# A change to a kernel

A Trainium2 kernel in raw Bass. Each change is traced through the code before it is run; then its result is given, and at the end why.

## The inputs

From the reference program:

~~~python
D_MODEL = 1024
BATCH = 1
SEQ = 512
DEPTH = 1
MEM_LEN = 256
MLA_HEADS = 8
MLA_Q_RANK = 384
MLA_KV_RANK = 128
MLA_NOPE = 64
MLA_ROPE = 32
MLA_V = 64
Q_BLOCK = 128
RET_HEADS = 4
RET_DK = 64
RET_DV = 128
RET_CHUNK = 128
X_HEADS = 4
X_DH = 128
N_BRANCH = 3
PEER_HEADS = 8
PEER_N_KEYS = 128
PEER_N_EXPERTS = PEER_N_KEYS * PEER_N_KEYS
PEER_TOPK = 16
PEER_DQ = 256
PEER_DHALF = PEER_DQ // 2
PEER_TOKEN_BLOCK = 128
ROPE_BASE = 10000.0
EPS = 1e-6
IN_SPLITS = (MLA_Q_RANK, MLA_KV_RANK, MLA_ROPE,
             RET_HEADS * RET_DK, RET_HEADS * RET_DK, RET_HEADS * RET_DV, RET_HEADS * RET_DV,
             X_HEADS * X_DH, N_BRANCH * D_MODEL)
IN_COLS = sum(IN_SPLITS)
kernel_name = "hybrid_mla_retention_memxattn_peer"
~~~

The reference program's inputs, by name, type and shape:

~~~text
x: float32 [1, 512, 1024]
mem: float32 [1, 256, 1024]
positions: int32 [1, 512]
attn_norm_g: float32 [1, 1024]
w_in: float32 [1, 1024, 5664]
mla_q_norm_g: float32 [1, 384]
w_uq: float32 [1, 384, 768]
mla_kv_norm_g: float32 [1, 128]
w_ukv: float32 [1, 128, 1024]
mla_qn_g: float32 [1, 96]
mla_kn_g: float32 [1, 96]
w_o_mla: float32 [1, 512, 1024]
ret_gn_g: float32 [1, 4, 128]
w_o_ret: float32 [1, 512, 1024]
mem_norm_g: float32 [1, 1024]
w_mem_kv: float32 [1, 1024, 1024]
x_qn_g: float32 [1, 128]
x_kn_g: float32 [1, 128]
w_o_cross: float32 [1, 512, 1024]
w_out: float32 [1, 1024, 1024]
ffn_norm_g: float32 [1, 1024]
peer_w_q: float32 [1, 1024, 2048]
peer_keys: float32 [1, 8, 2, 128, 128]
peer_u: float32 [1, 16384, 1024]
peer_v: float32 [1, 16384, 1024]
~~~

## The kernel

This version passes the check below. Parts that the changes do not touch are left out, as marked.

~~~python
from contextlib import ExitStack
import numpy as np
import concourse.bass as bass
from concourse import mybir
F32 = mybir.dt.float32
I32 = mybir.dt.int32
U32 = mybir.dt.uint32
ALU = mybir.AluOpType
ACT = mybir.ActivationFunctionType
AX = mybir.AxisListType
P = 128
D = 1024
S = 512
M = 256
T = S // P
KD = D // P
HA, NOPE, ROPE, VD = 8, 64, 32, 64
QK = NOPE + ROPE
QR, KVR = 384, 128
HR, RK, RV = 4, 64, 128
HX, XD = 4, 128
HP, NK, TOP = 8, 128, 16
EPS = 1e-6
SPLITS = (QR, KVR, ROPE, HR * RK, HR * RK, HR * RV, HR * RV, HX * XD, 3 * D)
OFF = [sum(SPLITS[:i]) for i in range(len(SPLITS))]
(C_Q, C_KV, C_KR, R_Q, R_K, R_V, R_G, X_Q, GATES) = OFF
COLS = sum(SPLITS)
CHUNKS = 12
CW = COLS // CHUNKS
EARLY = 6
LATE = ((CHUNKS - 2, 1), (CHUNKS - 2, 2), (CHUNKS - 2, 3), (CHUNKS - 1, 1), (CHUNKS - 1, 2), (CHUNKS - 1, 3))
UNITS = [(c, t) for c in range(EARLY, CHUNKS) for t in range(T) if (c, t) not in LATE] + list(LATE)
FIRST_LATE = len(UNITS) - len(LATE)
SLOT = KD * 512
NEG = -1e30
ATT_SCALE = QK ** -0.5
MEM_SCALE = XD ** -0.5
RING = 4
GAIN_LOADS, CONSTANT_LOADS = 5, 7
TWO_PI = 6.283185307179586
# ... lines 41 to 43 left out
PI_LOW = 3.1415925
ROUND = 12582912.0
GELU_A, GELU_B = 0.7978845608028654, 0.044715
K_ID = 0
K_DECAY = K_ID + P
K_XI = K_DECAY + HR * P
K_ZETA = K_XI + HR * P
K_IOTA = K_ZETA + HR
K_INV = K_IOTA + TOP
K_END = K_INV + 48
FRONT_USES = ([("cT", 4), ("xqT", 5), ("q0", 2), ("q1", 3), ("kv0", 2), ("kv1", 3),
# ... lines 55 to 62 left out
SETUP_USES = {2: EARLY, 3: EARLY, 4: EARLY, 5: EARLY, 6: 4, 7: 4}
BANK, ORDER, PER_BANK = {}, {}, {b: 0 for b in SETUP_USES}
# ... lines 65 to 67 left out
EVENTS = {"c_stats": 6, "c_rstd": 1, "c_normed": 6, "r_roped": 1, "kz": 1, "rg_tanh": 1,
          "qk_roped": 1, "ro_stats": 4, "ro_done": 1, "p_exp": HA, "gate_tanh": 3, "merged": 1, "mem_max": 2,
          "f_stats": 1, "f_rstd": 1, "xn_scaled": 1, "xn_done": 1, "best_sub": 1, "best_exp": 1, "handed": 1, "handed_rest": 1}
LAST_PRODUCT = ["kv1", "y0b", "y1b", "y2b", "ha", "hb", "pq0", "pq1", "pq2", "pq3"]
CHUNKS_PER_TILE = len(LAST_PRODUCT)
KEPT = HP - 2
DVE_LINKS = 150
PEER_LINKS = HP * 3
STEPS = (["stats", "latent_rstd", "latent_scale", "turn_latents", "turn_ret", "q_proj", "kv_proj", "ret_scores",
# ... lines 77 to 81 left out
         + ["top3", "choice3", "place3"])
STEP = {name: i for i, name in enumerate(STEPS)}
QUANTUM = 2
QUANTA = (HP - 1) * TOP // QUANTUM
WEIGHTS = [1.8 if i >= STEP["query1"] else 1.0 for i in range(len(STEPS))]
PLACE = [sum(WEIGHTS[:i]) / (sum(WEIGHTS) + 1) for i in range(len(STEPS))]
UNITS_AFTER = {"stats": 2, "latent_rstd": 1, "latent_scale": 1, "kv_proj": 1, "ret_scores": 1, "qk_stats": 1,
               "ret_out": 1, "qk_norm": 1, "qk_rope": 1, **{f"att{i}": 1 for i in range(HA - 1)}, "att_out": 1,
               "score3": 2, "top3": 4}
assert sum(UNITS_AFTER.values()) == len(UNITS)
def build(nc, a, out):
    with ExitStack() as ctx:
        def sb(name, shape, dt=F32):
            return ctx.enter_context(nc.sbuf_tensor(name, shape, dt))
        def sem(name):
            return ctx.enter_context(nc.semaphore(name))
        wring = sb("wring", [P, 2, SLOT])
        ub = sb("ub", [P, RING, D])
        vb = sb("vb", [P, RING, D])
        pa = sb("pa", [P, GATES])
# ... lines 102 to 109 left out
        work = sb("work", [P, 4096])
# ... lines 111 to 141 left out
        ps = [ctx.enter_context(nc.psum_tensor(f"bank{b}", [P, 512], F32)) for b in range(8)]
        proj = nc.dram_tensor("proj_scratch", (S, COLS), F32, kind="Internal").ap()
# ... lines 144 to 152 left out
        scores = work[:, 0:2048].rearrange("p (h n) -> p h n", n=NK)
        cand = work[:, 2048:4096].rearrange("p (h n) -> p h n", n=TOP * TOP)
        hot = work[:, 0:2048].rearrange("p (h k j) -> p h k j", k=TOP, j=TOP)
        kTh = kT[:, :].rearrange("p (h s) -> p h s", s=S)
        memT = kT[:, 0:KD * M].rearrange("p (k m) -> p k m", m=M)
        memN = kT[:, KD * M:KD * M + 2 * D].rearrange("p (m d) -> p m d", d=D)
        xT = ub[:, :, :].rearrange("p r d -> p (r d)").rearrange("p (k s) -> p k s", s=S)
        stage = vb[:, :, :].rearrange("p r d -> p (r d)")[:, 0:2 * T * CW].rearrange("p (b t n) -> p b t n", b=2, t=T)
        pqT, cT, res = ssb, oT, merged
        rqT, rkT = mT[0:RK, 0:HR, :], mT[0:RK, HR:2 * HR, :]
        inner = merged[:, 0:HR * P].rearrange("p (h n) -> p h n", n=P)
        rxT = merged[0:RK, HR * P:2 * HR * P].rearrange("p (h n) -> p h n", n=P)
        rstd_x, rstd_m, c_st, qk_st = small[:, 0:4], small[:, 4:6], small[:, 8:14], small[:, 16:32]
        ro_st, f_st, mem_st, l_att = small[:, 32:36], small[:, 36:37], small[:, 40:42], small[:, 48:56]
# ... lines 167 to 174 left out
        w_in = [sem("weights_in_0"), sem("weights_in_1")]
        full = {b: sem(f"psum_full_{b}") for b in SETUP_USES}
        drained = {b: sem(f"psum_drained_{b}") for b in SETUP_USES}
        ev = {n: sem("ev_" + n) for n in EVENTS}
        s_parked = [sem("stage_parked_0"), sem("stage_parked_1")]
        s_pa, s_gt, s_h, s_mask = sem("projection_in"), sem("gates_in"), sem("residual_in"), sem("mask_in")
        s_sums, s_rope = sem("setup_sums"), sem("setup_rope")
        s_rstd, s_angles, s_mem_g, s_mem_keys = sem("setup_rstd"), sem("setup_angles"), sem("setup_mem_gain"), sem("memory_keys")
        s_x_g, s_ready = sem("setup_x_gain"), sem("setup_ready")
        units_done, unit_drained = sem("gate_units_done"), [sem("gate_unit_drained_0"), sem("gate_unit_drained_1")]
        dve_chain, act_chain = sem("dve_chain"), sem("act_chain")
        peer_chain = sem("peer_chain")
        u_in = [sem(f"u_in_{r}") for r in range(RING)]
        v_in = [sem(f"v_in_{r}") for r in range(RING)]
        dots, gelu_in, gelu_tanh = sem("dots_done"), sem("gelu_in"), sem("gelu_tanh")
        s_wts, s_diag, v_used = sem("weights_ready"), sem("diag_ready"), sem("v_used")
        s_taken, s_out = sem("sum_taken"), sem("out_stored")
        FULL = {name: full[b] for name, b in BANK.items()}
        DRAINED = {name: drained[b] for name, b in BANK.items()}
        def bank_free(name, t):
            return DRAINED[name], SETUP_USES[BANK[name]] + t * PER_BANK[BANK[name]] + ORDER[name]
        def computed(name, t):
            return FULL[name], SETUP_USES[BANK[name]] + t * PER_BANK[BANK[name]] + ORDER[name] + 1
        def in_sbuf(name, t):
            return DRAINED[name], SETUP_USES[BANK[name]] + t * PER_BANK[BANK[name]] + ORDER[name] + 1
        def event(name, t, k=None):
            return ev[name], t * EVENTS[name] + (EVENTS[name] if k is None else k)
        def key_tiles(t):
            return 1 if isinstance(t, int) else T
        def units_before(c):
            return sum(1 for chunk, _ in UNITS[:FIRST_LATE] if chunk < c)
        block = ctx.enter_context(nc.Block())
        @block.sync
        def _(sp):
            def w_in_chunk(i, b):
                if isinstance(i, int):
                    sp.wait_ge(full[7], 2 * b + 1)
                else:
                    sp.wait_ge(full[5], 2 * i + b - 1)
                    sp.nop(nofuse=True)
                sp.dma_start(wring[:, b, 0:KD * CW].rearrange("p (k n) -> p k n", n=CW),
                             a["w_in"][2 * i + b] if isinstance(i, int) else
                             a["w_in"][bass.ds(2 * i + b, 1), :, :, :].rearrange("o p k n -> p (o k) n"))\
                    .then_inc(w_in[b], 16)
            def gate_chunk(c, late=False):
                if late:
                    sp.wait_ge(*computed(("pq2", "pq3")[c % 2], 0))
                elif c == EARLY:
                    sp.wait_ge(full[5], EARLY)
                elif c == EARLY + 1:
                    sp.wait_ge(*computed("kv1", 0))
                else:
                    sp.wait_ge(units_done, units_before(c - 1))
                b = c % 2 if late else (c + 1) % 2
                sp.dma_start(wring[:, b, 0:KD * CW].rearrange("p (k n) -> p k n", n=CW), a["w_in"][c])\
                    .then_inc(w_in[b], 16)
            def park(i, b):
                for t in range(T):
                    sp.wait_ge(drained[2 + t], 2 * i + b + 1)
                sp.nop(nofuse=True)
                sp.dma_start(proj[:, bass.ds((2 * i + b) * CW, CW)].rearrange("(t p) n -> p t n", p=P),
                             stage[:, b, :, :]).then_inc(s_parked[b], 16)
            def park_gates(c, late=False):
                n = len(UNITS) if late and c == CHUNKS - 1 else FIRST_LATE + len(LATE) // 2 if late else units_before(c + 1)
                sp.wait_ge(unit_drained[0], (n + 1) // 2)
                sp.wait_ge(unit_drained[1], n // 2)
                t0, t1 = (1, T) if late else (0, 1) if (c, 1) in LATE else (0, T)
                sp.dma_start(proj[t0 * P:t1 * P, c * CW:(c + 1) * CW].rearrange("(t p) n -> p t n", p=P),
                             stage[:, c % 2, t0:t1, :]).then_inc(s_parked[c % 2], 16)
            for k, (name, n) in enumerate((("attn_norm_g", KD), ("mem_norm_g", KD), ("mla_q_norm_g", 3),
                                           ("mla_kv_norm_g", 1), ("x_qn_g", 1))):
                at = (0, KD, 2 * KD, 2 * KD + 3, 2 * KD + 4)[k]
                sp.dma_start(gcols[:, at:at + n], a[name]).then_inc(s_gains, 16)
            sp.dma_start(memT, a["memT"].rearrange("(k p) m -> p k m", p=P)).then_inc(s_memT, 16)
            for b in range(2):
                sp.dma_start(wring[:, b, :].rearrange("p (k n) -> p k n", n=512),
                             a["w_mem_kv"].rearrange("o (k p) n -> p (o k) n", p=P)[:, :, b * 512:b * 512 + 512])\
                    .then_inc(w_in[b], 16)
                if b:
                    continue
# ... lines 255 to 257 left out
                for dst, name in ((grow[:, :], "ffn_norm_g"), (gnrow[:, :], "ret_gn_g"), (qkrow[:, 0, :], "mla_qn_g"),
                                  (qkrow[:, 1, :], "mla_kn_g"), (mkrow[:, :], "x_kn_g")):
                    src = a[name]
                    if name == "ret_gn_g":
                        src = src.rearrange("o h d -> o (h d)")
                    sp.dma_start(dst, src.broadcast_to((P, src.shape[1]))).then_inc(s_const, 16)
            sp.dma_start(hx[:, :, :], a["x"].rearrange("o (t p) d -> p (o t) d", p=P)).then_inc(s_x, 16)
            sp.dma_start(xT, a["xT"].rearrange("(k p) s -> p k s", p=P)).then_inc(s_xT, 16)
            w_in_chunk(0, 0)
            sp.dma_start(keysT[:, :, :], a["keysT"]).then_inc(s_keys, 16)
# ... lines 268 to 272 left out
            def chunk_sources():
                for name in ("w_o_mla", "w_o_ret", "w_o_cross"):
                    yield a[name].rearrange("o (k p) n -> p (o k) n", p=P), 1024, 4
                w_out = a["w_out"].rearrange("o (k p) n -> p (o k) n", p=P)
                for c in range(2):
                    yield w_out[:, :, c * 512:c * 512 + 512], 512, 8
                w_q = a["peer_w_q"].rearrange("o (k p) n -> p (o k) n", p=P)
                for c in range(4):
                    yield w_q[:, :, c * 512:c * 512 + 512], 512, 8
            def weights(t, c):
                b = c % 2
                if c >= 2:
                    sp.wait_ge(*computed(LAST_PRODUCT[c - 2], t))
                else:
                    sp.wait_ge(*computed(LAST_PRODUCT[c - 2], t - 1))
                sp.nop(nofuse=True)
                load_weights(c)
            def load_weights(c):
                b = c % 2
                if c == 0:
                    sp.dma_start(wring[:, b, 0:3 * HA * QK].rearrange("p (k n) -> p k n", n=HA * QK),
                                 a["w_uq"].rearrange("o (k p) n -> p (o k) n", p=P)).then_inc(w_in[b], 16)
                    sp.dma_start(wring[:, b, 2304:2304 + 1024], a["w_ukv"].rearrange("o p n -> (o p) n"))\
                        .then_inc(w_in[b], 16)
                else:
                    src, n, k = list(chunk_sources())[c - 1]
                    sp.dma_start(wring[:, b, :].rearrange("p (k n) -> p k n", n=n), src).then_inc(w_in[b], 16)
            def front(t):
                rows = bass.ds(t * P, P)
                sp.wait_ge(*event("ro_done", t - 1))
                sp.nop(nofuse=True)
                sp.dma_start(pa[:, :], proj[rows, 0:GATES]).then_inc(s_pa, 16)
                sp.wait_ge(*in_sbuf(f"s{HA - 1}", t - 1))
                sp.nop(nofuse=True)
                sp.dma_start(mask[:, :], a["mask"][rows, :]).then_inc(s_mask, 16)
                sp.wait_ge(*event("handed_rest", t - 1))
                sp.nop(nofuse=True)
                sp.dma_start(h_next, a["x"].rearrange("o s d -> (o s) d")[rows, :]).then_inc(s_h, 16)
                weights(t, 0)
                weights(t, 1)
                for br in range(3):
                    sp.wait_ge(*in_sbuf(f"y{(br - 1) % 3}b", t if br else t - 1))
                    sp.nop(nofuse=True)
                    sp.dma_start(gt[:, :], proj[rows, GATES + br * D:GATES + br * D + D]).then_inc(s_gt, 16)
                    weights(t, 2 + br)
                for c in range(5, CHUNKS_PER_TILE):
                    weights(t, c)
            def store(t):
                sp.wait_ge(s_taken, t + 2)
                sp.nop(nofuse=True)
                sp.dma_start(out.rearrange("o s d -> (o s) d")[bass.ds(t * P, P), :], res[:, :]).then_inc(s_out, 16)
                sp.wait_ge(s_out, 16 * (t + 1))
                sp.nop(nofuse=True)
            def first_front():
                sp.wait_ge(full[5], EARLY - 1)
                load_weights(0)
                park(EARLY // 2 - 1, 0)
                gate_chunk(EARLY)
                park(EARLY // 2 - 1, 1)
                sp.dma_start(mask[:, :], a["mask"][0:P, :]).then_inc(s_mask, 16)
                for b in range(2):
                    sp.wait_ge(s_parked[b], 16 * (EARLY // 2))
                sp.dma_start(pa[:, :], proj[0:P, 0:GATES]).then_inc(s_pa, 16)
                sp.wait_ge(s_ready, 1)
                sp.dma_start(h_next, a["x"][0, 0:P, :]).then_inc(s_h, 16)
                for c in range(EARLY + 1, CHUNKS):
                    gate_chunk(c)
                    park_gates(c - 1)
                sp.wait_ge(units_done, units_before(CHUNKS - 1))
                load_weights(1)
                for br in range(3):
                    for b in range(2):
                        sp.wait_ge(s_parked[b], 16 * (EARLY // 2 + br + 1))
                    if br:
                        sp.wait_ge(*in_sbuf(f"y{br - 1}b", 0))
                    sp.dma_start(gt[:, :], proj[0:P, GATES + br * D:GATES + br * D + D]).then_inc(s_gt, 16)
                    if br == 0:
                        park_gates(CHUNKS - 1)
                        sp.wait_ge(units_done, FIRST_LATE)
                        load_weights(2)
                    else:
                        weights(0, 2 + br)
                for c in range(5, CHUNKS_PER_TILE):
                    weights(0, c)
                for c in (CHUNKS - 2, CHUNKS - 1):
                    gate_chunk(c, late=True)
                for c in (CHUNKS - 2, CHUNKS - 1):
                    park_gates(c, late=True)
                for b in range(2):
                    sp.wait_ge(s_parked[b], 16 * (CHUNKS // 2 + 1))
            first_front()
            with sp.Fori(1, T) as t:
                front(t)
                store(t - 1)
            store(T - 1)
        @block.gpsimd
        def _(pool):
            def gather(dst, table, t, h, k, arrived, used):
                n = t * (HP * TOP) + h * TOP + k
                pool.wait_ge(used, n + 1)
                pool.nop(nofuse=True)
                pool.indirect_dma_start(dst[:, k % RING, :], None, table, bass.IndirectOffsetOnAxis(
                    ap=idx[:, h * TOP + k:h * TOP + k + 1], axis=0)).then_inc(arrived[k % RING], 16)
            def head(u=None, v=None):
                for k in range(TOP):
                    if u:
                        gather(ub, a["peer_u"], *u, k, u_in, dots)
                    if v:
                        gather(vb, a["peer_v"], *v, k, v_in, v_used)
            def heads(t):
                for h in range(1, HP):
                    if h == KEPT:
                        pool.wait_ge(*event("handed_rest", t))
                    head((t, h), (t, h - 1))
            pool.wait_ge(*event("handed", 0))
            pool.wait_ge(units_done, len(UNITS))
            head((0, 0))
            for b in range(2):
                pool.wait_ge(s_parked[b], 16 * (CHUNKS // 2 + 1))
            with pool.Fori(1, T) as t:
                heads(t - 1)
                pool.wait_ge(*event("handed", t))
                head((t, 0), (t - 1, HP - 1))
            heads(T - 1)
            head(v=(T - 1, HP - 1))
        @block.scalar
        def _(act):
            A = nc.scalar.activation
            def setup():
                act.wait_ge(s_memN, 16)
                for m in range(2):
                    if m:
                        act.wait_ge(s_sums, m)
                    A(merged[:, :], memN[:, m, :], ACT.Square, scale=D ** -0.5,
                      accum_out=rstd_m[:, m:m + 1]).then_inc(s_sums, 1)
                act.wait_ge(s_x, 16)
                for t in range(T):
                    act.wait_ge(s_sums, 2 + t)
                    A(merged[:, :], hx[:, t, :], ACT.Square, scale=D ** -0.5,
                      accum_out=rstd_x[:, t:t + 1]).then_inc(s_sums, 1)
                act.wait_ge(s_angles, 1)
                for i in range(2):
                    A(rope[:, :, i, :], work[:, 192 * (1 + i):192 * (2 + i)].rearrange("p (t n) -> p t n", n=48),
                      ACT.Sin).then_inc(s_rope, 1)
            def drain_projection(i):
                for b in range(2):
                    for t in (0, 2):
                        act.wait_ge(full[2 + t], 2 * i + b + 1)
                        if not isinstance(i, int):
                            act.wait_ge(s_parked[b], 16 * i)
                        A(stage[:, b, t, :], ps[2 + t][:, 0:CW], ACT.Copy, scale=rstd_x[:, t:t + 1])\
                            .then_inc(drained[2 + t], 1)
            def gate_unit(u):
                c, t = UNITS[u]
                if u % 2 and u < FIRST_LATE:
                    return
                act.wait_ge(units_done, u + 1)
                act.wait_ge(s_parked[c % 2], 16 * (c // 2 if u < FIRST_LATE else CHUNKS // 2))
                A(stage[:, c % 2, t, :], ps[u % 2][:, 0:CW], ACT.Copy, scale=rstd_x[:, t:t + 1])\
                    .then_inc(unit_drained[u % 2], 1)
            setup()
            act.wait_ge(s_rstd, 1)
            drain_projection(0)
            with act.Fori(1, EARLY // 2) as i:
                drain_projection(i)
            def gate_tanh(t, br):
                act.wait_ge(s_gt, 16 * (3 * t + br + 1))
                A(gt[:, :], gt[:, :], ACT.Tanh, scale=0.5).then_inc(ev["gate_tanh"], 1)
            def front(t):
                yield STEP["stats"]
# ... lines 443 to 445 left out
                for j, (at, n) in enumerate(parts):
                    A(tmp[:, junk[j]:junk[j] + n], pa[:, at:at + n], ACT.Square, scale=n ** -0.5,
                      accum_out=c_st[:, j:j + 1]).then_inc(ev["c_stats"], 1)
                A(rth[:, :], pa[:, R_G:R_G + 512], ACT.Tanh, scale=0.5).then_inc(ev["rg_tanh"], 1)
                yield STEP["latent_scale"]
                act.wait_ge(*event("c_rstd", t))
                for j, (at, n) in enumerate(parts):
                    A(pa[:, at:at + n], pa[:, at:at + n], ACT.Copy, scale=c_st[:, j:j + 1]).then_inc(ev["c_normed"], 1)
                yield STEP["turn_latents"]
                act.wait_ge(*computed("cT", t))
# ... lines 456 to 460 left out
                bank = ps[BANK["xqT"]]
                A(xqT[:, :, :], bank[:, :], ACT.Copy, scale=gcols[:, 2 * KD + 4:2 * KD + 5]).then_inc(DRAINED["xqT"], 1)
                yield STEP["ret_out"]
                act.wait_ge(*computed("ro", t))
# ... lines 465 to 498 left out
                act.wait_ge(*computed("roT", t))
                A(oT[:, :, :], ps[BANK["roT"]][:, :], ACT.Copy, scale=0.5).then_inc(DRAINED["roT"], 1)
                gate_tanh(t, 1)
                yield STEP["mem_probs"]
                for h in range(HX):
                    act.wait_ge(*event("mem_max", t, h // 2 + 1))
                    ins = A(ssb[:, h // 2, (h % 2) * M:(h % 2) * M + M], ps[6 + h // 2][:, (h % 2) * M:(h % 2) * M + M],
                            ACT.Exp, scale=MEM_SCALE, bias=mmax[:, h:h + 1], accum_out=l_mem[:, h:h + 1])
# ... lines 507 to 523 left out
                act.wait_ge(*in_sbuf("hb", t))
                A(tmp[:, :], h_next, ACT.Square, scale=D ** -0.5, accum_out=f_st).then_inc(ev["f_stats"], 1)
                yield STEP["xn"]
                act.wait_ge(*event("f_rstd", t))
                A(xn_next, h_next, ACT.Copy, scale=f_st).then_inc(ev["xn_scaled"], 1)
                yield STEP["turn_xn"]
                for i in range(2):
                    act.wait_ge(*computed(f"xT{i}", t))
                    nc.scalar.copy(mT[:, 4 * i:4 * i + 4, :], ps[BANK[f"xT{i}"]][:, :]).then_inc(DRAINED[f"xT{i}"], 1)
                for c in range(4):
                    yield STEP[f"query_end{c}"]
# ... lines 535 to 539 left out
                yield STEP["choice3"]
                act.wait_ge(*event("best_sub", t))
                A(besub, besub, ACT.Exp).then_inc(ev["best_exp"], 1)
            def peer_tanh(t, h):
                act.wait_ge(gelu_in, t * HP + h + 1)
                A(acts[:, 2, :], acts[:, 2, :], ACT.Tanh, scale=GELU_A).then_inc(gelu_tanh, 1)
            def peer(u, v, k0):
                for k in range(k0, k0 + QUANTUM):
                    if v:
                        t, h = v
                        n = t * (HP * TOP) + h * TOP + k
                        if k == 0:
                            act.wait_ge(s_wts, t * HP + h + 1)
                        act.wait_ge(v_used, n + 1)
                        A(diag[:, k % RING, :], ident, ACT.Copy, scale=wts[:, h % 2, k:k + 1]).then_inc(s_diag, 1)
                if u and k0 + QUANTUM == TOP:
                    peer_tanh(*u)
            weave(front, peer, gate_unit, act)
        @block.tensor
        def _(pe):
            mm, tr = nc.tensor.matmul, nc.tensor.transpose
            def project(i, b):
                pe.wait_ge(w_in[b], 16 * (i + 2))
                w = wring[:, b, 0:KD * CW].rearrange("p (k n) -> p k n", n=CW)
                for t in range(T):
                    if b or not isinstance(i, int):
                        pe.wait_ge(drained[2 + t], 2 * i + b)
                    for k in range(KD):
                        ins = mm(ps[2 + t][:, 0:CW], xT[:, k, t * P:(t + 1) * P], w[:, k, :],
                                 start=(k == 0), stop=(k == KD - 1))
                    ins.then_inc(full[2 + t], 1)
            def gate_unit(u):
                c, t = UNITS[u]
                if u < FIRST_LATE:
                    b, loads = (c + 1) % 2, c // 2 + (4 if c % 2 else 2)
                else:
                    b, loads = c % 2, 1 + CHUNKS // 2 + 5 + (2 if c % 2 == 0 else 1)
                pe.wait_ge(w_in[b], 16 * loads)
                if u >= 2:
                    pe.wait_ge(unit_drained[u % 2], u // 2)
                w = wring[:, b, 0:KD * CW].rearrange("p (k n) -> p k n", n=CW)
                for k in range(KD):
                    ins = mm(ps[u % 2][:, 0:CW], xT[:, k, t * P:(t + 1) * P], w[:, k, :],
                             start=(k == 0), stop=(k == KD - 1))
                ins.then_inc(units_done, 1)
                if u == len(UNITS) - 1:
                    pe.wait_ge(unit_drained[0], len(UNITS) // 2)
                    pe.wait_ge(unit_drained[1], len(UNITS) // 2)
            def memory_product(j):
                c, m = divmod(j, 2)
                pe.wait_ge(w_in[c], 16)
                if j >= 2:
                    pe.wait_ge(drained[6 + j % 2], 2)
                w = wring[:, c, :].rearrange("p (k n) -> p k n", n=512)
                for k in range(KD):
                    ins = mm(ps[6 + j % 2][:, :], memT[:, k, m * P:(m + 1) * P], w[:, k, :],
                             start=(k == 0), stop=(k == KD - 1))
                ins.then_inc(full[6 + j % 2], 1)
            def memory_turn(j):
                pe.wait_ge(s_mem_keys, j + 1)
                for h in range(2):
                    ins = tr(ps[6 + j % 2][:, h * P:(h + 1) * P], tmp[:, 256 * j + h * XD:256 * j + (h + 1) * XD], ident)
                ins.then_inc(full[6 + j % 2], 1)
# ... lines 603 to 618 left out
                project(i, 1)
            def weights(t, c):
                b = c % 2
                if c == 0 and isinstance(t, int):
                    pe.wait_ge(w_in[b], 16 * (1 + EARLY // 2 + 2))
                else:
                    setup_loads = 1 + CHUNKS // 2 + (0 if isinstance(t, int) else 1)
                    pe.wait_ge(w_in[b], 16 * (setup_loads + (2 if b == 0 else 1) + t * (6 if b == 0 else 5) + c // 2))
                return wring[:, b, :]
            def turn(bank, src, n, rows=P):
                for j in range(n):
                    ins = tr(bank[0:rows, j * P:(j + 1) * P], src(j), ident)
                return ins
            def branch_out(t, c, names, src):
                pe.wait_ge(*in_sbuf(src, t))
                w = weights(t, c).rearrange("p (k n) -> p k n", n=1024)
                for i, name in enumerate(names):
                    pe.wait_ge(*bank_free(name, t))
                    bank = ps[BANK[name]]
                    for k in range(4):
                        ins = mm(bank[:, :], oT[:, k, :], w[:, k, i * 512:i * 512 + 512], start=(k == 0), stop=(k == 3))
                    ins.then_inc(FULL[name], 1)
            def front(t):
                yield STEP["turn_latents"]
                pe.wait_ge(*event("c_normed", t))
                pe.wait_ge(*bank_free("cT", t))
                turn(ps[BANK["cT"]], lambda j: pa[:, C_Q + j * P:C_Q + (j + 1) * P], 4).then_inc(FULL["cT"], 1)
                pe.wait_ge(*bank_free("xqT", t))
                turn(ps[BANK["xqT"]], lambda j: pa[:, X_Q + j * P:X_Q + (j + 1) * P], 4).then_inc(FULL["xqT"], 1)
                yield STEP["turn_ret"]
                pe.wait_ge(*event("r_roped", t))
                for name, at in (("rqT", R_Q), ("rkT", R_K)):
                    pe.wait_ge(*bank_free(name, t))
                    pe.nop(nofuse=True)
                    turn(ps[BANK[name]], lambda j: pa[:, at + j * RK:at + (j + 1) * RK], 4, RK).then_inc(FULL[name], 1)
                yield STEP["q_proj"]
                pe.wait_ge(*in_sbuf("cT", t))
# ... lines 656 to 682 left out
                ins.then_inc(FULL["ro"], 1)
                pe.wait_ge(*event("kz", t))
                pe.wait_ge(*bank_free("rinc", t))
                for h in range(HR):
# ... lines 687 to 689 left out
                for step, names in (("turn_q", ("qT0", "qT1")), ("turn_k", ("kT0", "kT1"))):
                    yield STEP[step]
                    pe.wait_ge(*event("qk_roped", t))
                    for name in names:
                        at = ("qT0", "qT1", "kT0", "kT1").index(name)
                        pe.wait_ge(*bank_free(name, t))
                        turn(ps[BANK[name]], lambda j: qk[:, 4 * at + j, :], 4, QK).then_inc(FULL[name], 1)
                for step in range(HA + 3):
                    yield STEP[f"att{step}"]
# ... lines 699 to 805 left out
            def peer(u, v, k0):
                if not v:
                    return
                t, h = v
                if h == 0 and k0 == 0:
                    pe.wait_ge(s_taken, t + 1)
                for k in range(k0, k0 + QUANTUM):
                    n = t * (HP * TOP) + h * TOP + k
                    pe.wait_ge(s_diag, n + 1)
                    pe.wait_ge(v_in[k % RING], 16 * (t * (HP * TOP // RING) + h * (TOP // RING) + k // RING + 1))
                    for i in range(2):
                        ins = mm(ps[i][:, :], diag[:, k % RING, :], vb[:, k % RING, i * 512:i * 512 + 512],
                                 start=(h == 0 and k == 0), stop=(h == HP - 1 and k == TOP - 1))
                    ins.then_inc(v_used, 1)
            weave(front, peer, gate_unit, pe)
        @block.vector
        def _(dve):
            V = nc.vector
            def make_link(chain, base):
                state_ = {"n": 0}
                def link(ins, hold=False):
                    state_["n"] += 1
                    ins.then_inc(chain, 1)
                    dve.wait_ge(chain, base + state_["n"])
                    if hold:
                        dve.nop(nofuse=True)
                return link, state_
            def rsqrt(link, x, n):
                y, s = nwt[:, 0:n], nwt[:, 16:16 + n]
                link(V.tensor_scalar(x, x, EPS, None, ALU.add))
                link(V.tensor_scalar(y.bitcast(U32), x.bitcast(U32), 1, None, ALU.logical_shift_right))
                link(V.tensor_scalar(y.bitcast(I32), y.bitcast(I32), -1.0, 1597463007.0, ALU.mult, ALU.add))
                for _ in range(3):
                    link(V.scalar_tensor_tensor(out=s, in0=y, scalar=-0.5, in1=y, op0=ALU.mult, op1=ALU.mult))
                    link(V.tensor_tensor(s, s, x, ALU.mult))
                    link(V.scalar_tensor_tensor(out=y, in0=s, scalar=1.5, in1=y, op0=ALU.add, op1=ALU.mult))
                return y
# ... lines 843 to 857 left out
            def memory_keys(j):
# ... lines 859 to 865 left out
                sqk = kz[:, :, :].rearrange("p h n -> p (h n)").rearrange("p (h n) -> p h n", n=XD)
                V.tensor_scalar(keys, kv[:, :, 0:XD], rstd_m[:, m:m + 1], None, ALU.mult).then_inc(drained[bank], 1)
                dve.wait_ge(drained[bank], use + 1)
                link(V.tensor_tensor(sqk, keys, keys, ALU.mult))
# ... lines 870 to 875 left out
            def memory_keys_out(j):
                c, m = divmod(j, 2)
                bank, use = 6 + j % 2, 2 * (j // 2)
                dve.wait_ge(full[bank], use + 2)
                V.tensor_copy(mkT[:, 2 * c:2 * c + 2, m * P:(m + 1) * P],
                              ps[bank][:, 0:256].rearrange("p (h n) -> p h n", n=P)).then_inc(drained[bank], 1)
# ... lines 882 to 899 left out
            def drain_projection(i, b):
                for t in (1, 3):
                    if not isinstance(i, int):
                        dve.wait_ge(s_parked[b], 16 * i)
                    dve.wait_ge(full[2 + t], 2 * i + b + 1)
                    V.tensor_scalar(stage[:, b, t, :], ps[2 + t][:, 0:CW], rstd_x[:, t:t + 1], None, ALU.mult)\
                        .then_inc(drained[2 + t], 1)
            def gate_unit(u):
                c, t = UNITS[u]
                if u % 2 == 0 or u >= FIRST_LATE:
                    return
                dve.wait_ge(units_done, u + 1)
                dve.wait_ge(s_parked[c % 2], 16 * (c // 2))
                V.tensor_scalar(stage[:, c % 2, t, :], ps[1][:, 0:CW], rstd_x[:, t:t + 1], None, ALU.mult)\
                    .then_inc(unit_drained[1], 1)
            dve.wait_ge(s_gains, 16 * GAIN_LOADS)
            dve.wait_ge(s_memT, 16)
            for k in range(KD):
                ins = V.tensor_scalar(memT[:, k, :], memT[:, k, :], gcols[:, KD + k:KD + k + 1], None, ALU.mult)
            ins.then_inc(s_mem_g, 1)
# ... lines 920 to 936 left out
            y = rsqrt(link, rstd_x, T)
            V.tensor_copy(rstd_x, y).then_inc(s_rstd, 1)
            dve.wait_ge(s_rstd, 1)
            angles()
# ... lines 941 to 943 left out
            with dve.Fori(1, EARLY // 2) as i:
                drain_projection(i, 0)
                drain_projection(i, 1)
            dve.wait_ge(s_rope, 2)
            V.memset(kT[:, :], 0.0).then_inc(s_ready, 1)
            setup_links = _n["n"]
# ... lines 950 to 1012 left out
            def spread(x, heads, n):
                return x.rearrange("p (h o) -> p h o", o=1).broadcast_to((P, heads, n))
            def front(t):
# ... lines 1016 to 1083 left out
                V.tensor_tensor(flat, flat, rth[:, :], ALU.mult).then_inc(ev["ro_done"], 1)
# ... lines 1085 to 1136 left out
                for c in range(4):
# ... lines 1138 to 1143 left out
                    place(link, t, c)
                dve.wait_ge(*event("best_exp", t))
                link(V.tensor_reduce(gsum, besub, AX.X, ALU.add))
                link(V.reciprocal(gsum, gsum))
# ... lines 1148 to 1151 left out
            def handoff(t):
                V.tensor_copy(idx[:, 0:KEPT * TOP], idxn[:, 0:KEPT * TOP])
                V.tensor_copy(gate[:, :], gaten[:, :])
                V.tensor_copy(xn_cur, xn_next).then_inc(ev["handed"], 1)
                dve.wait_ge(*event("handed", t))
            def handoff_rest(t):
                V.tensor_copy(idx[:, KEPT * TOP:], idxn[:, KEPT * TOP:])
                V.tensor_copy(h_cur, h_next).then_inc(ev["handed_rest"], 1)
                dve.wait_ge(*event("handed_rest", t))
            def peer(u, v, k0):
                if not u:
                    return
                t, h = u
                for k in range(k0, k0 + QUANTUM):
                    dve.wait_ge(u_in[k % RING], 16 * (t * (HP * TOP // RING) + h * (TOP // RING) + k // RING + 1))
                    V.tensor_tensor_reduce(out=ub[:, k % RING, :], in0=ub[:, k % RING, :], in1=xn_cur, scale=1.0,
                                           scalar=0.0, op0=ALU.mult, op1=ALU.add, accum_out=acts[:, 0, k:k + 1])\
                        .then_inc(dots, 1)
                if k0 + QUANTUM < TOP:
                    return
                link, n = make_link(peer_chain, t * PEER_LINKS + h * 3)
                dve.wait_ge(dots, RING + t * (HP * TOP) + (h + 1) * TOP)
                x, c = acts[:, 0, :], acts[:, 1, :]
                link(V.tensor_tensor(c, x, x, ALU.mult))
                link(V.tensor_scalar(c, c, GELU_B, 1.0, ALU.mult, ALU.add))
                V.tensor_tensor(acts[:, 2, :], c, x, ALU.mult).then_inc(gelu_in, 1)
                link(V.tensor_tensor(acts[:, 3, :], x, gate[:, h * TOP:(h + 1) * TOP], ALU.mult))
                dve.wait_ge(gelu_tanh, t * HP + h + 1)
                V.scalar_tensor_tensor(out=wts[:, h % 2, :], in0=acts[:, 2, :], scalar=1.0, in1=acts[:, 3, :],
                                       op0=ALU.add, op1=ALU.mult).then_inc(s_wts, 1)
            def finish(t):
                dve.wait_ge(v_used, RING + (t + 1) * HP * TOP)
                if isinstance(t, int):
                    dve.wait_ge(s_out, 16 * t)
                for i in range(2):
                    ins = V.tensor_tensor(res[:, i * 512:i * 512 + 512], ps[i][:, :], h_cur[:, i * 512:i * 512 + 512], ALU.add)
                ins.then_inc(s_taken, 1)
                dve.wait_ge(s_taken, t + 2)
            weave(front, peer, gate_unit, dve, handoff, handoff_rest, finish)
_LG = np.log(1.0 - 2.0 ** (-5.0 - np.arange(HR, dtype=np.float32))).astype(np.float32)
CHUNK_DECAY = [float(x) for x in np.exp(_LG * np.float32(P))]
def weave(front, peer, gate_unit, eng, handoff=None, handoff_rest=None, finish=None):
    steps, unit = front(0), 0
# ... lines 1195 to 1198 left out
        for _ in range(UNITS_AFTER.get(name, 0)):
            gate_unit(unit)
            unit += 1
    if handoff:
        handoff(0)
        handoff_rest(0)
    for k in range(0, TOP, QUANTUM):
        peer((0, 0), None, k)
    with eng.Fori(1, T) as t:
        steps = front(t)
        reached = next(steps)
        for q in range(QUANTA):
            h, k = divmod(q * QUANTUM, TOP)
# ... lines 1212 to 1228 left out
_DIRECT = ["x", "mem", "ffn_norm_g", "ret_gn_g", "mla_qn_g", "mla_kn_g", "x_kn_g", "w_uq", "w_ukv", "w_o_mla", "w_o_ret", "w_o_cross", "w_out",
           "w_mem_kv", "peer_w_q"]
def kernel(**inputs):
# ... lines 1232 to 1253 left out
    for at, d in ((K_INV, ROPE), (K_INV + ROPE // 2, RK)):
# ... lines 1255 to 1259 left out
    for name, arr in laid.items():
        arr = np.ascontiguousarray(arr)
        arrays["in_" + name] = arr
        aps[name] = nc.dram_tensor("in_" + name, arr.shape, mybir.dt.from_np(arr.dtype), kind="ExternalInput").ap()
    out = nc.dram_tensor("out_0", (1, S, D), F32, kind="ExternalOutput").ap()
# ... lines 1265 to 1268 left out
~~~

## The check

Each version is built for the chip and then run in the instruction-level simulator with its race detector on. The run must end, and the outputs must be finite and agree with the reference within bounds. A version can fail by a data race, a semaphore race, a deadlock, NaN or inf, wrong values, a read of memory that it has not written, or a refusal by the build. The simulator fills memory that was never written with NaN and refuses most reads of bytes that still belong to an earlier tile.

## Change 1, to the kernel above

~~~diff
--- before.py
+++ after.py
@@ -28,9 +28,10 @@
 CHUNKS = 12
 CW = COLS // CHUNKS
 EARLY = 6
-LATE = ((CHUNKS - 2, 1), (CHUNKS - 2, 2), (CHUNKS - 2, 3), (CHUNKS - 1, 1), (CHUNKS - 1, 2), (CHUNKS - 1, 3))
-UNITS = [(c, t) for c in range(EARLY, CHUNKS) for t in range(T) if (c, t) not in LATE] + list(LATE)
-FIRST_LATE = len(UNITS) - len(LATE)
+NEEDED = [(c, t) for c in range(EARLY, CHUNKS) for t in range(T if c < EARLY + 2 else 1)]
+LATE = [(c, t) for c in (CHUNKS - 2, CHUNKS - 1) for t in range(1, T)]
+FINAL = [(c, t) for c in (CHUNKS - 4, CHUNKS - 3) for t in range(1, T)]
+UNITS = NEEDED + LATE + FINAL
 SLOT = KD * 512
 NEG = -1e30
 ATT_SCALE = QK ** -0.5
@@ -85,10 +86,9 @@
 QUANTA = (HP - 1) * TOP // QUANTUM
 WEIGHTS = [1.8 if i >= STEP["query1"] else 1.0 for i in range(len(STEPS))]
 PLACE = [sum(WEIGHTS[:i]) / (sum(WEIGHTS) + 1) for i in range(len(STEPS))]
-UNITS_AFTER = {"stats": 2, "latent_rstd": 1, "latent_scale": 1, "kv_proj": 1, "ret_scores": 1, "qk_stats": 1,
-               "ret_out": 1, "qk_norm": 1, "qk_rope": 1, **{f"att{i}": 1 for i in range(HA - 1)}, "att_out": 1,
-               "score3": 2, "top3": 4}
-assert sum(UNITS_AFTER.values()) == len(UNITS)
+UNITS_AFTER = {"stats": 2, "latent_rstd": 1, "latent_scale": 1, "kv_proj": 1, "qk_stats": 1, "ret_out": 1, "qk_norm": 1,
+               "qk_rope": 1, "att0": 1, "att2": 1, "att4": 1, "score3": 2, "top3": 4}
+assert sum(UNITS_AFTER.values()) == len(NEEDED + LATE)
 def build(nc, a, out):
     with ExitStack() as ctx:
         def sb(name, shape, dt=F32):
@@ -156,8 +156,8 @@
         kTh = kT[:, :].rearrange("p (h s) -> p h s", s=S)
         memT = kT[:, 0:KD * M].rearrange("p (k m) -> p k m", m=M)
         memN = kT[:, KD * M:KD * M + 2 * D].rearrange("p (m d) -> p m d", d=D)
-        xT = ub[:, :, :].rearrange("p r d -> p (r d)").rearrange("p (k s) -> p k s", s=S)
-        stage = vb[:, :, :].rearrange("p r d -> p (r d)")[:, 0:2 * T * CW].rearrange("p (b t n) -> p b t n", b=2, t=T)
+        xT = vb[:, :, :].rearrange("p r d -> p (r d)").rearrange("p (k s) -> p k s", s=S)
+        stage = ub[:, :, :].rearrange("p r d -> p (r d)")[:, 0:2 * T * CW].rearrange("p (b t n) -> p b t n", b=2, t=T)
         pqT, cT, res = ssb, oT, merged
         rqT, rkT = mT[0:RK, 0:HR, :], mT[0:RK, HR:2 * HR, :]
         inner = merged[:, 0:HR * P].rearrange("p (h n) -> p h n", n=P)
@@ -181,6 +181,7 @@
         s_sums, s_rope = sem("setup_sums"), sem("setup_rope")
         s_rstd, s_angles, s_mem_g, s_mem_keys = sem("setup_rstd"), sem("setup_angles"), sem("setup_mem_gain"), sem("memory_keys")
         s_x_g, s_ready = sem("setup_x_gain"), sem("setup_ready")
+        s_extra = sem("first_gate_chunk_in")
         units_done, unit_drained = sem("gate_units_done"), [sem("gate_unit_drained_0"), sem("gate_unit_drained_1")]
         dve_chain, act_chain = sem("dve_chain"), sem("act_chain")
         peer_chain = sem("peer_chain")
@@ -201,8 +202,15 @@
             return ev[name], t * EVENTS[name] + (EVENTS[name] if k is None else k)
         def key_tiles(t):
             return 1 if isinstance(t, int) else T
-        def units_before(c):
-            return sum(1 for chunk, _ in UNITS[:FIRST_LATE] if chunk < c)
+        def unit_of(c, t):
+            return UNITS.index((c, t))
+        def unit_stage(u):
+            c, t = UNITS[u]
+            if (c, t) in FINAL:
+                return work[:, (u - unit_of(*FINAL[0])) * CW:(u - unit_of(*FINAL[0]) + 1) * CW]
+            if t and c == CHUNKS - 1:
+                return pa[:, (t - 1) * CW:t * CW]
+            return stage[:, c % 2, t, :]
         block = ctx.enter_context(nc.Block())
         @block.sync
         def _(sp):
@@ -216,16 +224,22 @@
                              a["w_in"][2 * i + b] if isinstance(i, int) else
                              a["w_in"][bass.ds(2 * i + b, 1), :, :, :].rearrange("o p k n -> p (o k) n"))\
                     .then_inc(w_in[b], 16)
-            def gate_chunk(c, late=False):
-                if late:
-                    sp.wait_ge(*computed(("pq2", "pq3")[c % 2], 0))
+            def gate_chunk(c, t):
+                b = c % 2
+                if (c, t) in FINAL:
+                    sp.wait_ge(units_done, unit_of(c + 2, t) + T - 1)
+                elif t:
+                    sp.wait_ge(*computed(("pq2", "pq3")[b], 0))
                 elif c == EARLY:
+                    sp.wait_ge(s_rope, 2)
+                    sp.dma_start(work[:, 0:KD * CW].rearrange("p (k n) -> p k n", n=CW), a["w_in"][c]).then_inc(s_extra, 16)
+                    return
+                elif c == EARLY + 1:
                     sp.wait_ge(full[5], EARLY)
-                elif c == EARLY + 1:
+                elif c == EARLY + 2:
                     sp.wait_ge(*computed("kv1", 0))
                 else:
-                    sp.wait_ge(units_done, units_before(c - 1))
-                b = c % 2 if late else (c + 1) % 2
+                    sp.wait_ge(units_done, unit_of(c - 1, 0))
                 sp.dma_start(wring[:, b, 0:KD * CW].rearrange("p (k n) -> p k n", n=CW), a["w_in"][c])\
                     .then_inc(w_in[b], 16)
             def park(i, b):
@@ -234,13 +248,21 @@
                 sp.nop(nofuse=True)
                 sp.dma_start(proj[:, bass.ds((2 * i + b) * CW, CW)].rearrange("(t p) n -> p t n", p=P),
                              stage[:, b, :, :]).then_inc(s_parked[b], 16)
-            def park_gates(c, late=False):
-                n = len(UNITS) if late and c == CHUNKS - 1 else FIRST_LATE + len(LATE) // 2 if late else units_before(c + 1)
+            def park_gates(c, t0):
+                u = unit_of(c, t0)
+                t1 = 1 if t0 == 0 and c >= EARLY + 2 else T
+                n = u + t1 - t0
                 sp.wait_ge(unit_drained[0], (n + 1) // 2)
                 sp.wait_ge(unit_drained[1], n // 2)
-                t0, t1 = (1, T) if late else (0, 1) if (c, 1) in LATE else (0, T)
-                sp.dma_start(proj[t0 * P:t1 * P, c * CW:(c + 1) * CW].rearrange("(t p) n -> p t n", p=P),
-                             stage[:, c % 2, t0:t1, :]).then_inc(s_parked[c % 2], 16)
+                if (c, t0) in FINAL:
+                    at = (u - unit_of(*FINAL[0])) * CW
+                    src = work[:, at:at + (t1 - t0) * CW].rearrange("p (t n) -> p t n", n=CW)
+                elif t0 and c == CHUNKS - 1:
+                    src = pa[:, 0:(t1 - t0) * CW].rearrange("p (t n) -> p t n", n=CW)
+                else:
+                    src = stage[:, c % 2, t0:t1, :]
+                sp.dma_start(proj[t0 * P:t1 * P, c * CW:(c + 1) * CW].rearrange("(t p) n -> p t n", p=P), src)\
+                    .then_inc(s_parked[c % 2], 16)
             for k, (name, n) in enumerate((("attn_norm_g", KD), ("mem_norm_g", KD), ("mla_q_norm_g", 3),
                                            ("mla_kv_norm_g", 1), ("x_qn_g", 1))):
                 at = (0, KD, 2 * KD, 2 * KD + 3, 2 * KD + 4)[k]
@@ -326,8 +348,9 @@
             def first_front():
                 sp.wait_ge(full[5], EARLY - 1)
                 load_weights(0)
+                gate_chunk(EARLY, 0)
                 park(EARLY // 2 - 1, 0)
-                gate_chunk(EARLY)
+                gate_chunk(EARLY + 1, 0)
                 park(EARLY // 2 - 1, 1)
                 sp.dma_start(mask[:, :], a["mask"][0:P, :]).then_inc(s_mask, 16)
                 for b in range(2):
@@ -335,10 +358,11 @@
                 sp.dma_start(pa[:, :], proj[0:P, 0:GATES]).then_inc(s_pa, 16)
                 sp.wait_ge(s_ready, 1)
                 sp.dma_start(h_next, a["x"][0, 0:P, :]).then_inc(s_h, 16)
-                for c in range(EARLY + 1, CHUNKS):
-                    gate_chunk(c)
-                    park_gates(c - 1)
-                sp.wait_ge(units_done, units_before(CHUNKS - 1))
+                for c in range(EARLY + 2, CHUNKS):
+                    park_gates(c - 2, 0)
+                    gate_chunk(c, 0)
+                park_gates(CHUNKS - 2, 0)
+                sp.wait_ge(units_done, len(NEEDED))
                 load_weights(1)
                 for br in range(3):
                     for b in range(2):
@@ -347,19 +371,22 @@
                         sp.wait_ge(*in_sbuf(f"y{br - 1}b", 0))
                     sp.dma_start(gt[:, :], proj[0:P, GATES + br * D:GATES + br * D + D]).then_inc(s_gt, 16)
                     if br == 0:
-                        park_gates(CHUNKS - 1)
-                        sp.wait_ge(units_done, FIRST_LATE)
+                        park_gates(CHUNKS - 1, 0)
+                        sp.wait_ge(units_done, unit_of(CHUNKS - 1, 0))
                         load_weights(2)
                     else:
                         weights(0, 2 + br)
                 for c in range(5, CHUNKS_PER_TILE):
                     weights(0, c)
                 for c in (CHUNKS - 2, CHUNKS - 1):
-                    gate_chunk(c, late=True)
+                    gate_chunk(c, 1)
                 for c in (CHUNKS - 2, CHUNKS - 1):
-                    park_gates(c, late=True)
+                    gate_chunk(c - 2, 1)
+                    park_gates(c, 1)
+                for c in (CHUNKS - 4, CHUNKS - 3):
+                    park_gates(c, 1)
                 for b in range(2):
-                    sp.wait_ge(s_parked[b], 16 * (CHUNKS // 2 + 1))
+                    sp.wait_ge(s_parked[b], 16 * (CHUNKS // 2 + 2))
             first_front()
             with sp.Fori(1, T) as t:
                 front(t)
@@ -385,10 +412,10 @@
                         pool.wait_ge(*event("handed_rest", t))
                     head((t, h), (t, h - 1))
             pool.wait_ge(*event("handed", 0))
+            pool.wait_ge(s_parked[0], 16 * (CHUNKS // 2 + 1))
+            pool.wait_ge(s_parked[1], 16 * (CHUNKS // 2))
+            head((0, 0))
             pool.wait_ge(units_done, len(UNITS))
-            head((0, 0))
-            for b in range(2):
-                pool.wait_ge(s_parked[b], 16 * (CHUNKS // 2 + 1))
             with pool.Fori(1, T) as t:
                 heads(t - 1)
                 pool.wait_ge(*event("handed", t))
@@ -424,11 +451,16 @@
                             .then_inc(drained[2 + t], 1)
             def gate_unit(u):
                 c, t = UNITS[u]
-                if u % 2 and u < FIRST_LATE:
+                if u % 2 and u < len(NEEDED):
                     return
                 act.wait_ge(units_done, u + 1)
-                act.wait_ge(s_parked[c % 2], 16 * (c // 2 if u < FIRST_LATE else CHUNKS // 2))
-                A(stage[:, c % 2, t, :], ps[u % 2][:, 0:CW], ACT.Copy, scale=rstd_x[:, t:t + 1])\
+                if (c, t) in FINAL:
+                    act.wait_ge(*event("handed", 0))
+                elif c == CHUNKS - 1 and t:
+                    act.wait_ge(*event("ro_done", 0))
+                else:
+                    act.wait_ge(s_parked[c % 2], 16 * (c // 2 if u < len(NEEDED) else CHUNKS // 2))
+                A(unit_stage(u), ps[u % 2][:, 0:CW], ACT.Copy, scale=rstd_x[:, t:t + 1])\
                     .then_inc(unit_drained[u % 2], 1)
             setup()
             act.wait_ge(s_rstd, 1)
@@ -568,16 +600,23 @@
                         ins = mm(ps[2 + t][:, 0:CW], xT[:, k, t * P:(t + 1) * P], w[:, k, :],
                                  start=(k == 0), stop=(k == KD - 1))
                     ins.then_inc(full[2 + t], 1)
+            def slot_loads(b):
+                return 1 + EARLY // 2 + (2 if b == 0 else 3)
             def gate_unit(u):
                 c, t = UNITS[u]
-                if u < FIRST_LATE:
-                    b, loads = (c + 1) % 2, c // 2 + (4 if c % 2 else 2)
+                b = c % 2
+                if c == EARLY:
+                    pe.wait_ge(s_extra, 16)
+                    w = work[:, 0:KD * CW].rearrange("p (k n) -> p k n", n=CW)
                 else:
-                    b, loads = c % 2, 1 + CHUNKS // 2 + 5 + (2 if c % 2 == 0 else 1)
-                pe.wait_ge(w_in[b], 16 * loads)
+                    w = wring[:, b, 0:KD * CW].rearrange("p (k n) -> p k n", n=CW)
+                    if u < len(NEEDED):
+                        loads = 1 + EARLY // 2 + (2 if b == 0 else 0) + (c - EARLY - (0 if b == 0 else 1)) // 2 + b
+                    else:
+                        loads = slot_loads(b) + 5 + (2 if b == 0 else 1) + (0 if (c, t) in LATE else 1)
+                    pe.wait_ge(w_in[b], 16 * loads)
                 if u >= 2:
                     pe.wait_ge(unit_drained[u % 2], u // 2)
-                w = wring[:, b, 0:KD * CW].rearrange("p (k n) -> p k n", n=CW)
                 for k in range(KD):
                     ins = mm(ps[u % 2][:, 0:CW], xT[:, k, t * P:(t + 1) * P], w[:, k, :],
                              start=(k == 0), stop=(k == KD - 1))
@@ -622,8 +661,8 @@
                 if c == 0 and isinstance(t, int):
                     pe.wait_ge(w_in[b], 16 * (1 + EARLY // 2 + 2))
                 else:
-                    setup_loads = 1 + CHUNKS // 2 + (0 if isinstance(t, int) else 1)
-                    pe.wait_ge(w_in[b], 16 * (setup_loads + (2 if b == 0 else 1) + t * (6 if b == 0 else 5) + c // 2))
+                    late = 0 if isinstance(t, int) else 2
+                    pe.wait_ge(w_in[b], 16 * (slot_loads(b) + late + (2 if b == 0 else 1) + t * (6 if b == 0 else 5) + c // 2))
                 return wring[:, b, :]
             def turn(bank, src, n, rows=P):
                 for j in range(n):
@@ -906,11 +945,11 @@
                         .then_inc(drained[2 + t], 1)
             def gate_unit(u):
                 c, t = UNITS[u]
-                if u % 2 == 0 or u >= FIRST_LATE:
+                if u % 2 == 0 or u >= len(NEEDED):
                     return
                 dve.wait_ge(units_done, u + 1)
                 dve.wait_ge(s_parked[c % 2], 16 * (c // 2))
-                V.tensor_scalar(stage[:, c % 2, t, :], ps[1][:, 0:CW], rstd_x[:, t:t + 1], None, ALU.mult)\
+                V.tensor_scalar(unit_stage(u), ps[1][:, 0:CW], rstd_x[:, t:t + 1], None, ALU.mult)\
                     .then_inc(unit_drained[1], 1)
             dve.wait_ge(s_gains, 16 * GAIN_LOADS)
             dve.wait_ge(s_memT, 16)
@@ -1202,6 +1241,8 @@
     if handoff:
         handoff(0)
         handoff_rest(0)
+    for unit in range(len(NEEDED + LATE), len(UNITS)):
+        gate_unit(unit)
     for k in range(0, TOP, QUANTUM):
         peer((0, 0), None, k)
     with eng.Fori(1, T) as t:
~~~

### Trace

1. Hunks in diff order.
 - Constants: `NEEDED`, `LATE`, `FINAL` replace the old `UNITS` order; `UNITS_AFTER` is thinned.
 - `xT` moves from `ub` to `vb`, and `stage` from `vb` to `ub`.
 - New semaphore `s_extra`; new `unit_of` and `unit_stage` (targets `work`, `pa`, `stage`).
 - SP: `gate_chunk` and `park_gates` are rewritten (slots of `wring`, `w_in`, `s_extra`, `s_parked`); `first_front` is reordered; the closing wait becomes `CHUNKS // 2 + 2`.
 - Pool: `head((0, 0))` waits on `s_parked` instead of `units_done`.
 - ACT `gate_unit`: `FINAL` waits `handed`, late chunk 11 waits `ro_done`.
 - PE: `slot_loads`, new counts in `gate_unit` and `weights`.
 - DVE `gate_unit`: writes `unit_stage(u)`.
 - `weave`: the `FINAL` units run after the handoffs.

2. Units and sizes. COLS = 5664, CW = 472, KD*CW = 3776. `NEEDED` is 4+4+1+1+1+1 = 12 (u 0–11), `LATE` is u 12–17, `FINAL` is u 18–23. `UNITS_AFTER` sums to 2 plus ten ones for the singles from `latent_rstd` to `att4`, plus 2+4: 18 = `len(NEEDED + LATE)`. `work` holds 4096 floats, against 3776 for chunk 6 and 6*472 = 2832 for `FINAL`. `pa` has 2592 columns against 3*472 = 1416. `ub` and `vb` are 4096 each, against 3776 and 4096. All fit.

3. Do the `w_in` counts still match? Slot 0: memory 1, chunks 0, 2, 4 give 4, `load_weights(0)` gives 6, chunk 8 gives 7, chunk 10 gives 8. PE for c=8 waits 6+1 = 7, for c=10 waits 8. `weights` c=2 waits 6+2+1 = 9, the next load. Weights 2, 4, 6, 8 bring 12, late chunk 10 brings 13 (6+5+2 = 13), final chunk 8 brings 14. At t=1, c=0: 6+2+2+6 = 16 = 14+2. Slot 1: 4, chunks 7, 9, 11 give 7; weight 1 is 8 (7+1); weights to 9 give 12; late 11 is 13 = 7+5+1; final 9 is 14; t=1 c=1 is 7+2+1+5 = 15. The counts agree.

4. Is a slot overwritten while PE still reads it? Chunk 7 waits `full[5], EARLY`, so chunk 5 is finished. Chunk 8 waits `kv1`, after `w_uq`/`w_ukv`. Chunk 9 waits `units_done` 8 (chunk 7 is units 4–7), chunk 10 waits 9, chunk 11 waits 10. `load_weights(1)` waits 12 and `load_weights(2)` waits 11. Final 8 waits 12+3 = 15 and final 9 waits 15+3 = 18, exactly the late units of that slot. Tile 1's loads follow the final parks, whose `unit_drained` waits cover all 24. No overwrite.

5. Chunk 6 in `work`. SP waits `s_rope` 2, hence the last printed reader of the angle columns has finished. PE waits `s_extra` 16. Units 0–3 run by `latent_scale`, and DVE drains u=3 after `units_done` 4, so DVE's later writes to `work` are ordered after PE's read. Aliases and `rotate` are partly left out, so an earlier scratch use of `work` cannot be judged.

6. Can the new order deadlock? SP parks 6, then loads 8 after `kv1`; PE needs chunk 8 only at u=8 (`qk_rope`). Park 7 needs u 4–7 and chunk 9 needs `units_done` 8, which precede u=9 at `att0`. Chunk 10 needs unit 8; chunk 11 needs unit 9. At the tail, late 10 and late 11 need `pq2` and `pq3`; final 8, park 10, final 9, park 11, park 8, park 9 each need only units whose chunks are loaded before them. ACT's `FINAL` drain needs `handed`, which DVE raises before entering `peer`; `peer` needs the pool, which needs the late-10 park only. No cycle is visible.

7. `unit_drained`. Parity is by u in the `gate_unit` of PE, ACT and DVE; DVE drains odd u up to 11, ACT afterwards. PE's unit 13 waits `unit_drained[1]` 6 before ACT can drain it, so the handover between the two engines is ordered. Chunk 8's park has n = 9: 5 and 4, correct.

8. `pa` as late stage: ACT waits `ro_done`, the same event that lets SP refill `pa`, and by `score3` ACT has also passed later PE products such as `roT`. SP refills `pa` only after `s_parked[1]` reaches 128. `work` in `FINAL`: ACT waits `handed`, so DVE's choice work is done; the next score writes need tile 1's query weights, loaded after both park counts reach 128. Both closed on printed lines.

9. DRAM `proj`. Branch 0 reads columns 2592–3615, through chunk 7; the waits are 64 and 64. Branch 1 needs 8 and 9 at 80. Branch 2 needs 10 and 11 at 96. Final rows are 128 and up, read only from tile 1 after 128. Ordered.

10. Pool and `ub`. `head((0, 0))` overwrites `ub`, where `stage` lives, so parks out of `stage` must be complete. Parks on `s_parked[0]`: chunks 0, 2, 4, 6, 8, 10 (96), late 10 as the seventh (112), final 8 as the eighth (128). On `s_parked[1]`: 1, 3, 5, 7, 9, 11 (96), late 11 from `pa` (112), final 9 (128). The pool waits
 `pool.wait_ge(s_parked[0], 16 * (CHUNKS // 2 + 1))` = 112 and `s_parked[1]` = 96.
 For index 1: SP itself saw 96 at branch 2 before it issued the seventh, so 96 can only mean the first six.

11. For index 0: can the eighth DMA be in flight while the seventh is? SP issues `park_gates(10, 1)` and never waits for 112. `park_gates(8, 1)` waits only `unit_drained` 11 and 10. Those come from ACT units 18–20, whose gate is `act.wait_ge(*event("handed", 0))`; the `s_parked` wait sits in the `else` branch that `FINAL` skips. `handed` comes from DVE, which does not look at the late park. Final chunk 8 itself was loaded before the seventh park was issued. No line makes the seventh's completion precede the eighth's issue.

12. Does issue order on SP rescue this? The Trainium skill's DMA page says completion is not FIFO per issuing engine, and that two DMAs in flight sharing one semaphore let the later one's increments fill an earlier wait. From 96, partial increments of both can reach 112 while late chunk 10 is still being read from `stage[:, 0, 1:4]`. The pool could then gather into `ub` under that read. The wait at 112 can thus be met by different increments.

13. Was this present before? Previously every park of one index waited on the preceding one through the stage-reuse waits, and the pool waited at the index's last count, 7. The removal of that chain by staging `FINAL` in `work` makes the 112 wait an intermediate one. The final SP wait of 128 is a total and is safe; index 1's seventh and eighth overlap too, but nobody waits on 112 there.

14. Other pool removal: `units_done` 24 now stands before the loop, where the first `vb` gathers begin, so `xT` is free by then. Semaphore count grows by one.

15. Weighing. Counts, slots and staging close. The one open fault is the pool's wait on `s_parked[0]` at 112 against two unordered parks; the resulting `ub` overwrite is its consequence, so the ambiguous wait is met first. In ordinary timing the seventh finishes long before, so only the race detector would see it. The forecast is a semaphore race.

Verdict before the run: it fails with a semaphore race (chance of passing: 27 in 100).

### Result

The version failed with a semaphore race.

~~~text
SemaphoreRace: SP (I-233) increments semaphore 142:stage_parked_0 from 112 to 128 and is not ordered after Pool (I-382)'s wait for it >= 112, which can be met by SP (I-225) (incremented it to 112) and also by this update: on hardware the wait may pass after either.
~~~

## Trying a fix

Step 11 finds the fault: Pool (I-382)'s wait for 112 on `stage_parked_0` expects SP (I-225), late chunk 10, while SP (I-233), final chunk 8, can add its increments to 128 unordered. SP must see 112 before issuing the eighth park.

~~~diff
--- before.py
+++ after.py
@@ -385,4 +385,5 @@
                     park_gates(c, 1)
                 for c in (CHUNKS - 4, CHUNKS - 3):
+                    sp.wait_ge(s_parked[c % 2], 16 * (CHUNKS // 2 + 1))
                     park_gates(c, 1)
                 for b in range(2):
~~~

The eighth park of each index is now issued only after its seventh has fully landed, so the pool's 112 on index 0 can mean nothing else. Both seventh parks are issued before the new waits and need nothing from the eighth, so no cycle arises. Counts and the closing 128 stay. The remaining risk is a hidden conflict in `work` or `pa`, whose uses are partly left out; it weighs little. Chance of passing: 84 in 100.

The patched version passed the check.

The run confirms that the reported race is gone and the check passes; the patched version was not run on a chip. The patch cures the fault: the eighth park of index 0 is issued after the seventh has landed. "SP must see 112" is too strong, since a separate semaphore would also do. The wait for index 1 adds order nobody needs. The patch gives up the overlap of each index's last two parks.

## Why change 1 failed

A wait is sound when an increment that it did not count comes after the wait, or after the increments that it counted; the message reports that neither order holds. Before the change the count was the semaphore's last, and each reuse of `stage` waited for the preceding park. The Trainium skill's DMA page has engine completions of two DMAs in flight add up, so Pool could gather into `ub` while the park still reads `stage`.

The trace in hindsight. The forecast before the first run was right, and step 11 decided it. Step 6's "needs the late-10 park only" is false: Pool also waits for `handed` and for `s_parked[1]` at 96, which brings no cycle. Step 11's "was loaded before the seventh park was issued" holds only for the issue of that load: no wait on `w_in` for it precedes the park, so it may still be in flight. Step 13's "The removal of that chain by staging `FINAL` in `work` makes the 112 wait an intermediate one" mixes two things: the added eighth park makes 112 an intermediate count, and the staging in `work` takes away the order between the two parks. Step 15's "only the race detector would see it" is a guess about timing, against step 12's own account of partial increments. Step 5 left open earlier uses of `work` in left-out lines. Step 8's "closed on printed lines" is too strong for `work`, since the lines that write the scores there are left out. The patched version leaves the slot counts and the `work` staging unchanged and passes, which settles those doubts for the check.

To carry over. When a change adds a DMA to a semaphore that another engine waits on, recount that wait: if it is no longer the final total, look for an order that puts the later DMA's increments after the wait itself, or after the increments that the wait counts. Issuing the later DMA only once the earlier one has landed gives the second order. Staging the data in a different buffer can remove the reuse wait that gave this order.
